# A change to a kernel

A Trainium2 kernel in Tile. Each change is traced through the code before it is run; then its result is given, and at the end why.

## The inputs

From the reference program:

~~~python
D_MODEL = 1024
BATCH = 1
SEQ = 1024
DEPTH = 1
CHUNK = 64
P_DIM = 256
SB_HEAD_DIM = 64
SB_WIDTH = 3 * D_MODEL // 8
SB_HEADS = SB_WIDTH // SB_HEAD_DIM
SB_QBLOCK = 128
ML_HEADS = 4
ML_WIDTH = 3 * D_MODEL // 8
ML_HEAD_DIM = ML_WIDTH // ML_HEADS
CONV_K = 4
SGU_WIDTH = D_MODEL - SB_WIDTH - ML_WIDTH
SGU_GROUPS = 4
SGU_GROUP_DIM = SGU_WIDTH // SGU_GROUPS
SGU_BLOCK = 128
IN_SPLITS = (SB_WIDTH, SB_WIDTH, SB_WIDTH, ML_WIDTH, ML_WIDTH, ML_WIDTH, ML_WIDTH, ML_HEADS, ML_HEADS, SGU_WIDTH, SGU_WIDTH)
N_IN = 3 * SB_WIDTH + 4 * ML_WIDTH + 2 * ML_HEADS + 2 * SGU_WIDTH
N_GROUPS = 4
EXPERTS_PER_GROUP = 8
N_EXPERTS = N_GROUPS * EXPERTS_PER_GROUP
TOP_K = 2
D_EXPERT = D_MODEL // 4
MOE_BLOCK = 512
EPS = 1e-6
kernel_name = "hymba_style_sb_mlstm_gmlp_hmoe_ple"
F32 = jnp.float32
~~~

The reference program's inputs, by name, type and shape:

~~~text
x: float32 [1, 1024, 1024]
p: float32 [1, 1, 1024, 256]
norm1_g: float32 [1, 1024]
w_in: float32 [1, 1024, 3208]
conv_w: float32 [1, 4, 768]
conv_b: float32 [1, 768]
igate_b: float32 [1, 4]
fgate_b: float32 [1, 4]
mnorm_g: float32 [1, 384]
sb_out_g: float32 [1, 384]
sgu_ln_g: float32 [1, 256]
sgu_ln_b: float32 [1, 256]
sgu_w: float32 [1, 4, 128, 128]
sgu_b: float32 [1, 4, 128]
sgu_out_g: float32 [1, 256]
w_out: float32 [1, 1024, 1024]
norm2_g: float32 [1, 1024]
router_gw: float32 [1, 1024, 4]
router_gb: float32 [1, 4]
router_ew: float32 [1, 1024, 32]
router_eb: float32 [1, 32]
w_gate: float32 [1, 32, 1024, 256]
w_up: float32 [1, 32, 1024, 256]
w_down: float32 [1, 32, 256, 1024]
ple_norm_g: float32 [1, 1024]
ple_gate_w: float32 [1, 1024, 1024]
ple_proj_w: float32 [1, 256, 1024]
final_g: float32 [1024]
~~~

## The kernel

This version passes the check below. Parts that the changes do not touch are left out, as marked.

~~~python
import math
from contextlib import ExitStack
import concourse.bass as bass
import concourse.tile as tile
from concourse import mybir
from concourse.bass import ds
from concourse.masks import make_identity
from concourse._compat import with_exitstack
F32 = mybir.dt.float32
F16 = mybir.dt.float16
I32 = mybir.dt.int32
AF = mybir.ActivationFunctionType
OP = mybir.AluOpType
AX = mybir.AxisListType
PSUM = bass.MemoryType.PSUM
DRAM = bass.MemoryType.DRAM
P = 128
S = 1024
D = 1024
NT = S // P
KT = D // P
EPS = 1e-6
SW = 64.0
ISW = 1.0 / SW
# ... lines 25 to 27 left out
HM = 4
DM = 96
WM = HM * DM
WU = 256
NG = 4
CQA, CKA, CVA = 0, 384, 768
CQB, CKB, CVB, COB = 1152, 1536, 1920, 2304
CUC = 2696
NE = 32
EPG = 8
DE = 256
CAP = 128
# ... lines 40 to 46 stand in the diff
                  sgu_ln_g, sgu_ln_b, sgu_w, sgu_b, sgu_out_g, w_out, norm2_g,
                  router_gw, router_gb, router_ew, router_eb, w_gate, w_up, w_down,
                  ple_norm_g, ple_gate_w, ple_proj_w, final_g, out, dbg=None, stop=99):
    nc = tc.nc
    dbg = dbg or {}
    def pool(c, name, bufs=1, side="left", space=None):
        kw = {"space": space} if space is not None else {"side": side, "reuse_waits": "tile"}
        return c.enter_context(tc.tile_pool(name=name, bufs=bufs, **kw))
    const = pool(ctx, "const")
    dram = pool(ctx, "dram", space=DRAM)
    ps = pool(ctx, "ps", 1, space=PSUM)
    small = pool(ctx, "small", 4)
    jk = const.tile([P, D], F16, name="jk")
    turn = {}
    def bank(which, name, dt=F32, n=512):
        i = turn.get(which, 0)
        turn[which] = i + 1
        b = which[i % len(which)]
        return ps.tile([P, n], dt, tag="b" + b, name=name)
# ... lines 66 to 70 left out
    def rsq(ms, n, cnt, name, tag):
        a = small.tile([P, n], F32, name=name + "a", tag=tag + "a")
        nc.vector.tensor_scalar(a, ms, 1.0 / cnt, EPS, op0=OP.mult, op1=OP.add)
        r = small.tile([P, n], F32, name=name + "r", tag=tag + "r")
        nc.gpsimd.tensor_tensor(r, a, nhalf[:, :n], op=OP.pow)
        return r
    def rnorm(src, n, name, tag):
        ms = small.tile([P, 1], F32, name=name, tag=tag + "m")
        nc.scalar.activation(jk[:, :n], src, AF.Square, accum_out=ms)
        return rsq(ms, 1, n, name, tag)
    def split(hi, lo, src, scale):
        nc.scalar.activation(hi, src, AF.Copy, scale=scale)
        nc.vector.scalar_tensor_tensor(lo, src, scale, hi, op0=OP.mult, op1=OP.subtract)
    def mm3(o, a, w, first, last):
        nc.tensor.matmul(o, a[0], w[0], start=first, stop=False)
        nc.tensor.matmul(o, a[0], w[1], start=False, stop=False)
        nc.tensor.matmul(o, a[1], w[0], start=False, stop=last)
# ... lines 88 to 90 left out
    ident = const.tile([P, P], F32, name="ident")
# ... lines 92 to 102 left out
    tri = const.tile([P, P], F16, name="tri")
# ... lines 104 to 106 left out
    ones = const.tile([P, P], F16, name="ones")
    nc.vector.memset(ones, 1.0)
    one1 = const.tile([P, 1], F32, name="one1")
    nc.vector.memset(one1, 1.0)
    gy = const.tile([P, D], F32, name="gy")
    COLS = const.tile([P, 4, NT, HM], F32, name="COLS")
    gates = const.tile([P, 2, NT, HM], F32, name="gates")
    vec = const.tile([P, 64], F32, name="vec")
    zqk = dram.tile([2 * WM, S], F32, name="zqk")
    zvb = dram.tile([S, HM * (DM + 1)], F32, name="zvb")
    zob = dram.tile([S, WM], F32, name="zob")
    zyc = dram.tile([S, WU], F32, name="zyc")
    mxd = dram.tile([NT * HM, P], F32, name="mxd")
# ... lines 120 to 125 stand in the diff
    hp = pool(cL, "hT")
# ... lines 127 to 133 stand in the diff
        wl = wp.tile([P, KT, NB], F16, name=name + "l", tag="wl")
        parts = []
        for k0 in range(0, KT, 2):
            st = wp.tile([P, 2, NB], F32, name=f"{name}s{k0}", tag="wst", bufs=3)
            o = 0
            for c0, cn in cols:
                nc.sync.dma_start(st[:, :, o:o + cn],
                                  w_in[0, k0 * P:(k0 + 2) * P, c0:c0 + cn].rearrange("(k q) n -> q k n", q=P))
                o += cn
            parts.append((wh[:, k0:k0 + 2, :n], wl[:, k0:k0 + 2, :n], st[:, :, :n]))
        return wh, wl, parts
    def split_w(W):
        lo = lambda h, l, st: nc.vector.scalar_tensor_tensor(l, st, SW, h, op0=OP.mult, op1=OP.subtract)
        for n, (h, l, st) in enumerate(W[2]):
            if n:
                lo(*W[2][n - 1])
            nc.scalar.activation(h, st, AF.Copy, scale=SW)
            yield
        lo(*W[2][-1])
    def proj(name, m, n, ops, halves=True):
        pz = bank("012", name)
        for k in range(KT):
            a, w = ops(k)
            mm3(pz[:m, :n], a, w, k == 0, k == KT - 1)
            if halves and k == KT // 2 - 1:
                yield None
        yield pz
    def projT(name, W, c0, m, half):
        sl = slice(half * 512, half * 512 + 512)
        return proj(name, m, 512, lambda k: ([w[:, k, c0:c0 + m] for w in W[:2]], (hTh[:, k, sl], hTl[:, k, sl])))
    def projN(name, W, n, t, halves=True):
        sl = slice(t * P, t * P + P)
        return proj(name, P, n, lambda k: ((hTh[:, k, sl], hTl[:, k, sl]), [w[:, k, :n] for w in W[:2]]), halves)
    cR = ExitStack()
# ... lines 168 to 179 stand in the diff
        sl = slice(half * 512, half * 512 + 512)
        if qp is not None:
            for q, R in ((0, A), (1, B)):
                nc.scalar.activation(QH[R, q, sl], qp[R], AF.Copy, scale=ISW)
            for q, R in ((0, A), (1, B)):
                nc.vector.scalar_tensor_tensor(QL[R, q, sl], qp[R], ISW, QH[R, q, sl], op0=OP.mult, op1=OP.subtract)
            yield
            for T in (QH, QL):
                nc.sync.dma_start(T[B, 0, sl], T[A, 0, sl])
                nc.sync.dma_start(T[A, 1, sl], T[B, 1, sl])
        else:
            for q, R in ((0, A), (1, B)):
                nc.scalar.activation(KS[R, q, sl], kp[R], AF.Copy, scale=ISW)
            for q, R, O in ((0, A, B), (1, B, A)):
                nc.vector.scalar_tensor_tensor(KS[O, q, sl], kp[R], ISW, KS[R, q, sl],
                                               op0=OP.mult, op1=OP.subtract)
    def proj_qk(j, W, QK, *halves):
        for half in halves:
# ... lines 198 to 204 stand in the diff
        g1 = xp.tile([P, D], F32, name="g1", bufs=1)
        vrow = xp.tile([64, P], F32, name="vrow", bufs=1)
        nc.vector.memset(vrow, 0.0)
        for t in range(NT):
            sl = slice(t * P, t * P + P)
            xt = xp.tile([P, D], F32, name=f"x{t}", tag="x")
            nc.sync.dma_start(xt, x[0, sl, :])
            if t == 0:
                nc.scalar.dma_start(g1, rows(norm1_g, D))
                WV = load_w("wv", [(CVA, WA)])
                for _ in split_w(WV):
                    pass
            if t == 1:
                W0 = load_w("w0", [(CQA, P), (CKA, P)])
                for _ in split_w(W0):
                    pass
            r = rnorm(xt, D, f"r1_{t}", "n1")
# ... lines 222 to 230 left out
            if t % 4 == 3:
                for mms, then in proj_qk(0, W0, QKS[0], t // 4):
                    *_, pz = mms
                    for _ in then(pz):
                        pass
# ... lines 236 to 239 left out
        for src, o, n in ((sb_out_g, 0, WA), (mnorm_g, WA, WM), (sgu_out_g, WA + WM, WU)):
            nc.gpsimd.dma_start(gy[:, o:o + n], rows(src, n))
        pv = bank("56", "pvec")
        nc.tensor.transpose(pv[:, :64], vrow, ident[:64, :64])
        nc.vector.tensor_copy(vec, pv[:, :64])
        nc.gpsimd.dma_start(lgb[:, 0], rows(sgu_ln_g, WU))
        nc.gpsimd.dma_start(lgb[:, 1], rows(sgu_ln_b, WU))
        sw = xp.tile([P, NG, P], F32, name="sw", bufs=1)
        nc.sync.dma_start(sw, sgu_w[0].rearrange("g t s -> t g s"))
        nc.vector.memset(sw[0:64, :, 64:128], 0.0)
        pt = bank("56", "psw")
# ... lines 251 to 257 stand in the diff
    def advance():
        for g in list(side):
            if next(g, side) is side:
                side.remove(g)
    def sgu(i):
        u, vt = uv[:, i, 0], uv[:, i, 1].rearrange("p (g d) -> p g d", g=NG)
        st = u2.tile([P, NG, 6], F32, name=f"st{i}", tag="st")
        mv = u2.tile([P, NG, 2], F32, name=f"mv{i}", tag="mv")
        for g in range(NG):
            nc.vector.bn_stats(st[:, g], vt[:, g])
            nc.vector.bn_aggr(mv[:, g], st[:, g])
        r = rsq(mv[:, :, 1], NG, 1.0, f"rs{i}", "sv")
        yield
        vn = u2.tile([P, NG, 64], F32, name=f"vn{i}", tag="vn")
        for g in range(NG):
# ... lines 273 to 303 left out
        live = []
# ... lines 305 to 318 left out
        nc.scalar.activation(zr, zr, AF.Exp, scale=-1.0)
# ... lines 320 to 337 left out
    def conv_out(pz, jj, half):
# ... lines 339 to 348 left out
        nc.vector.tensor_scalar(ca, cx_[:, 3:], cw(3), vec[:, 40 + jj:41 + jj], op0=OP.mult, op1=OP.add)
        nc.vector.scalar_tensor_tensor(ca, cx_[:, 2:2 + S], cw(2), ca, op0=OP.mult, op1=OP.add)
        yield
        for tp in (1, 0):
            nc.vector.scalar_tensor_tensor(ca, cx_[:, tp:tp + S], cw(tp), ca, op0=OP.mult, op1=OP.add)
        sg = ev.tile([P, S], F32, name=f"cs{jj}", tag="ca", bufs=3)
        nc.vector.tensor_scalar(sg, ca, -1.0, ZCLAMP, op0=OP.mult, op1=OP.min)
        yield
        nc.scalar.activation(sg, sg, AF.Exp)
        nc.scalar.activation(sg, sg, AF.Ln, bias=one1)
        nc.scalar.activation(sg, sg, AF.Exp, scale=-1.0)
        nc.gpsimd.tensor_tensor(ca, ca, sg, op=OP.mult)
        nc.sync.dma_start(zqk[jj * P:(jj + 1) * P, :], ca)
    def proj_conv(b, W):
        for j in range(3):
            for half in range(2):
                yield (projT(f"pc{3 * b + j}{half}", W, j * P, P, half),
# ... lines 366 to 379 stand in the diff
            nc.tensor.transpose(pt[:R, q * P:(q + 1) * P], gates[:, q].rearrange("p t h -> p (t h)"), ident)
        yield
        nc.vector.tensor_scalar(li, pt[:R, 0:P], gb[:, 0:1], None, op0=OP.add)
        nc.vector.tensor_scalar(lf, pt[:R, P:2 * P], gb[:, 1:2], None, op0=OP.add)
        nc.vector.tensor_scalar(ga, lf, -1.0, None, op0=OP.mult)
        nc.vector.tensor_tensor(ga, lf, ga, op=OP.min)
        yield
        nc.scalar.activation(ga, ga, AF.Exp)
        nc.scalar.activation(ga, ga, AF.Ln, bias=one1[:R])
        yield
        nc.vector.scalar_tensor_tensor(lf, lf, 0.0, ga, op0=OP.min, op1=OP.subtract)
        nc.vector.tensor_tensor_scan(m0, lf, li, -1e30, op0=OP.add, op1=OP.max)
        nc.vector.tensor_tensor_scan(ga, one1[:R].to_broadcast([R, P]), lf, 0.0, op0=OP.mult, op1=OP.add)
        yield
        pt = bank("012", "gre")
        nc.tensor.transpose(pt[0:1, 0:R], ga[:, P - 1:P], ident[:R, :R])
        nc.tensor.transpose(pt[0:1, R:2 * R], m0[:, P - 1:P], ident[:R, :R])
        yield
        be = mi[:, HM + R:2 * R + HM]
# ... lines 399 to 408 left out
        nc.vector.tensor_tensor(nm, ga, m0, op=OP.subtract)
# ... lines 410 to 413 left out
        nc.scalar.activation(e2, nm, AF.Exp, bias=gb[:, 3:4])
        nc.sync.dma_start(dcd, e2[:, P - 1:P])
        nc.scalar.activation(e3, m0, AF.Exp, scale=-1.0, bias=gb[:, 2:3])
# ... lines 417 to 422 left out
    class Step:
        def __init__(self, h, i):
            self.h, self.i, self.n = h, i, (i + 1) * P
        def scores(self):
            QH, QL, KS = QKS[self.h // 2]
# ... lines 428 to 455 left out
        def turned(self):
# ... lines 457 to 481 left out
        def finish(self):
            h, i = self.h, self.i
            nc.vector.tensor_reduce(ya[:, i, h * DA:(h + 1) * DA], self.pa.rearrange("p l d -> p d l"),
                                    axis=AX.X, op=OP.add)
# ... lines 486 to 493 left out
    def projections():
# ... lines 495 to 503 left out
        for _ in split_w(W):
            pass
        nxt, sp = None, []
        def run(groups, first):
            for g, (mms, then) in enumerate(groups):
                for pz in mms:
                    if pz is not None:
                        fresh.append(then(pz))
                    yield
                if g == first:
                    sp.append(split_w(nxt))
                    side.append(sp[0])
            for g in sp:
                for _ in g:
                    pass
# ... lines 519 to 525 stand in the diff
            W = nxt
    with tc.manual_schedule(engines=FOUR):
        todo = projections()
        NJ, NS, LAG = 88, HA * NT, 8
        steps = [Step(h, i) for h in range(HA) for i in (0, 7, 1, 6, 2, 5, 3, 4)]
        done = 0
        def stage(s, *fns):
            if 0 <= s < NS:
                for f in fns:
                    getattr(steps[s], f)()
        for s in range(NS + LAG):
            for g in fresh:
                if next(g, side) is not side:
                    side.append(g)
# ... lines 540 to 549 left out
            if done < want:
                next(todo)
                done += 1
            stage(s - 6, "values")
            while done < want:
                next(todo)
                done += 1
            stage(s - 4, "turned")
            stage(s, "scores")
        while side:
            advance()
# ... lines 561 to 566 stand in the diff
    wol = op_.tile([P, KT, D], F16, name="wol")
    g2 = op_.tile([P, D], F32, name="g2")
    wr = op_.tile([P, KT, 2, 36], F16, name="wr")
    rb = op_.tile([P, 36], F32, name="rb")
    cM = ExitStack()
    mp = pool(cM, "mp", 1, "right")
    m2 = pool(cM, "m2", 2, "right")
    DC = mp.tile([DM, NT, HM], F32, name="DC")
    Cst = mp.tile([DM, HM, DM + 1], F32, name="Cst")
    bc = lambda a, n: a.unsqueeze(2).to_broadcast([P, HM, n])
    v97 = lambda a: a[:, :HM * 97].rearrange("p (h d) -> p h d", d=97)
    class Rows:
        def __init__(self, c):
            self.c, self.sl = c, slice(c * P, c * P + P)
        def load_m(self):
            c, sl = self.c, self.sl
            self.qk = m2.tile([DM, 2 * HM, P], F32, name=f"qk{c}", tag="qk")
# ... lines 584 to 591 left out
        def load_o(self):
            t, sl = self.c, self.sl
            self.yc = o2.tile([P, WU], F32, name=f"ycl{t}", tag="ycl")
            nc.sync.dma_start(self.yc, zyc[sl, :])
            self.xt = o2.tile([P, D], F32, name=f"xr{t}", tag="xr")
            nc.sync.dma_start(self.xt, x[0, sl, :])
        def decay(self):
            for h in range(HM):
                nc.vector.scalar_tensor_tensor(self.WT[:, h], self.WT[:, h], COLS[:, 0, self.c, h:h + 1], wmask,
                                               op0=OP.add, op1=OP.min)
            nc.scalar.activation(self.WT, self.WT, AF.Exp)
        def scores(self):
            c, qk = self.c, self.qk
            pS = bank("2", f"pS{c}")
            for h in range(HM):
                nc.tensor.matmul(pS[:, h * P:(h + 1) * P], qk[:, HM + h], qk[:, h], start=True, stop=True)
            if c < NT - 1:
# ... lines 609 to 627 stand in the diff
                    nc.tensor.matmul(pi[:, h * 97:(h + 1) * 97], self.qk[:, h], Cst[:, h], start=True, stop=True)
                nc.vector.tensor_tensor(nd, v97(pi), bc(COLS[:, 2, c], DM + 1), op=OP.mult)
                nc.vector.tensor_tensor(nd, nd, v97(pn), op=OP.add)
            else:
                nc.vector.tensor_copy(nd, v97(pn))
            dn = small.tile([P, HM], F32, name=f"dn{c}", tag="dn")
            nc.vector.scalar_tensor_tensor(dn, nd[:, :, DM], -1.0, COLS[:, 3, c], op0=OP.mult, op1=OP.max)
            nc.vector.tensor_tensor(dn, dn, nd[:, :, DM], op=OP.max)
            rd = small.tile([P, HM], F32, name=f"rd{c}", tag="rd")
            nc.vector.reciprocal(rd, dn)
# ... lines 638 to 645 stand in the diff
                return
            pc = bank("3", f"pcs{c}")
            for h in range(HM):
                nc.tensor.matmul(pc[:DM, h * 97:(h + 1) * 97], self.kt[:, h * DM:(h + 1) * DM], self.vw[:, h],
                                 start=True, stop=True)
            if c == 0:
                nc.vector.tensor_copy(Cst, v97(pc[:DM]))
            else:
                for h in range(HM):
                    nc.vector.scalar_tensor_tensor(Cst[:, h], Cst[:, h], DC[:, c, h:h + 1], pc[:DM, h * 97:(h + 1) * 97],
# ... lines 656 to 664 stand in the diff
            self.yb = hf
            tap("y", lambda d: d[self.sl, WA:WA + WM], hf)
        def turned(self):
            t = self.c
            self.yT = o2.tile([P, 2, KT, P], F16, name=f"yT{t}", tag="yT")
            pts = []
            for a, y in enumerate((ya[:, t], self.yb)):
                pt = bank("67", f"yt{t}{a}")
                for b in range(3):
                    nc.tensor.transpose(pt[:, b * P:(b + 1) * P], y[:, b * P:(b + 1) * P], ident)
                nc.tensor.transpose(pt[:, 3 * P:], self.yc[:, a * P:(a + 1) * P], ident)
                pts.append(pt.rearrange("p (k t) -> p k t", t=P))
            for a, pt in enumerate(pts):
                split(self.yT[:, 0, 4 * a:4 * a + 4], self.yT[:, 1, 4 * a:4 * a + 4], pt, 1.0)
        def out_mm(self, nh):
            ns = slice(nh * 512, nh * 512 + 512)
            self.po = bank("01", f"po{self.c}{nh}")
            for j, k in enumerate(KMAP):
                mm3(self.po, (self.yT[:, 0, j], self.yT[:, 1, j]), (woh[:, k, ns], wol[:, k, ns]), j == 0, j == KT - 1)
        def residual(self, nh):
            t = self.c
            if nh == 0:
                self.h2 = o2.tile([P, D], F32, name=f"h2{t}", tag="h2")
            ns = slice(nh * 512, nh * 512 + 512)
            nc.vector.scalar_tensor_tensor(self.h2[:, ns], self.po, ISW, self.xt[:, ns], op0=OP.mult, op1=OP.add)
            if nh:
                nc.sync.dma_start(h2s[self.sl, :], self.h2)
                tap("h2", lambda d: d[self.sl, :], self.h2)
                self.r = rnorm(self.h2, D, f"ro{t}", "no")
        def normed(self):
            t = self.c
            nc.vector.scalar_tensor_tensor(self.xt, self.h2, self.r, g2, op0=OP.mult, op1=OP.mult)
            self.hl = o2.tile([P, 2, D], F16, name=f"hl{t}", tag="hl")
            nc.scalar.activation(self.hl[:, 0], self.xt, AF.Copy)
            eng = nc.vector if t == NT - 1 else nc.gpsimd
            eng.tensor_tensor(self.hl[:, 1], self.xt, self.hl[:, 0], op=OP.subtract)
# ... lines 701 to 707 stand in the diff
                    nc.tensor.transpose(pt[:, k * P:(k + 1) * P], self.hl[:, a, k * P:(k + 1) * P], identh)
                (nc.vector.tensor_copy if a else nc.scalar.copy)(self.hT[:, a], pt.rearrange("p (k t) -> p k t", t=P))
        def logits(self):
            t = self.c
            pr = bank("2", f"pr{t}")[:, :72].rearrange("p (a n) -> p a n", a=2)
            for k in range(KT):
                nc.tensor.matmul(pr.rearrange("p a n -> p (a n)"), self.hT[:, 0, k], wr[:, k].rearrange("p a n -> p (a n)"),
                                 start=(k == 0), stop=False)
                nc.tensor.matmul(pr[:, 0, :], self.hT[:, 1, k], wr[:, k, 0], start=False, stop=(k == KT - 1))
            ls = small.tile([P, 36], F32, name=f"ls{t}", tag="ls")
            nc.vector.tensor_reduce(ls, pr.rearrange("p a n -> p n a"), axis=AX.X, op=OP.add)
            lt = small.tile([P, 36], F32, name=f"lt{t}", tag="lt")
            nc.vector.scalar_tensor_tensor(lt, ls, ISW, rb, op0=OP.mult, op1=OP.add)
            tap("lg", lambda d: d[self.sl, :], lt)
            sm = self.sm = lambda n, name, dt=F32: small.tile([P, n], dt, name=f"{name}{t}", tag=name)
# ... lines 723 to 756 left out
        def slots(self):
# ... lines 758 to 777 left out
    T = [Rows(c) for c in range(NT)]
# ... lines 779 to 781 left out
    with tc.tile_pool(name="wos", bufs=2, side="right", reuse_waits="tile") as wos:
        for k0 in range(0, KT, 2):
            st = wos.tile([P, 2, D], F32, name=f"wos{k0}", tag="wos")
# ... lines 785 to 796 left out
        for a in range(4):
            nc.gpsimd.dma_start(tab.rearrange("(a q r) c -> a q r c", q=P, a=4)[a], fill)
    wi = op_.tile([P, 4], F32, name="wi")
    nc.gpsimd.iota(wi, pattern=[[-1, 4]], base=4, channel_multiplier=0, allow_small_or_imprecise_dtypes=True)
    ei = op_.tile([P, NE], F32, name="ei")
    nc.gpsimd.iota(ei, pattern=[[1, NE]], base=0, channel_multiplier=0, allow_small_or_imprecise_dtypes=True)
    vals = op_.tile([P, NT, 2, 4], I32, name="vals")
    for k in range(2):
        nc.gpsimd.iota(vals[:, :, k, 0], pattern=[[P, NT]], base=0, channel_multiplier=1)
        nc.gpsimd.iota(vals[:, :, k, 1], pattern=[[P, NT]], base=k * S, channel_multiplier=1)
    nc.gpsimd.memset(vals[:, :, :, 3:4], 0)
    vf32 = vals.bitcast(F32)
    Macc = op_.tile([P, NE], F16, name="Macc")
    nc.vector.memset(Macc, 0.0)
    sc = []
    o2 = pool(cM, "o2", 2, "right")
    T[0].load_o()
    T[1].load_o()
    def load_e(e, wg, wu, wd):
        g = []
        for a, w in enumerate((wg, wu)):
            st = wst.tile([P, KT, DE], F32, name=f"gst{e}{a}", tag="wst")
            nc.sync.dma_start(st, w.rearrange("(k q) n -> q k n", q=P))
            g.append(st)
# ... lines 821 to 863 stand in the diff
            self.e, self.tb, self.xg, self.g, self.wx, self.wd = e, tb, xg, g, wx, wd
            self.w = w
        def load(self):
            self.st = load_e(self.e, *self.w)
        def split_g(self, a):
            if a == 0:
                self.gw = [self.g.tile([P, KT, 2 * DE], F16, name=f"g{p_}{self.e}", tag=f"g{p_}") for p_ in "hl"]
            cs = slice(a * DE, (a + 1) * DE)
            split(self.gw[0][:, :, cs], self.gw[1][:, :, cs], self.st[0][a], SW)
        def split_d(self):
            self.dw = [self.wd.tile([P, 2, D], F16, name=f"d{p_}{self.e}", tag=f"d{p_}") for p_ in "hl"]
            split(self.dw[0], self.dw[1], self.st[1], SW)
        def gather(self):
            nc.gpsimd.indirect_dma_start(
                out=self.xg.rearrange("p a k n -> p (a k n)"), out_offset=None, in_=hn2s,
                in_offset=bass.IndirectOffsetOnAxis(ap=self.tb[:, 0:1], axis=0),
                bounds_check=S - 1, oob_is_err=False)
        def turned(self):
            self.xT = self.wx.tile([P, 2, KT, P], F16, name=f"xT{self.e}", tag="xT")
            for a in range(2):
                pt = bank("01", f"xt{self.e}{a}", F16, 1024)
                for k in range(KT):
                    nc.tensor.transpose(pt[:, k * P:(k + 1) * P], self.xg[:, a, k], identh)
                (nc.vector.tensor_copy if a else nc.scalar.copy)(self.xT[:, a], pt.rearrange("p (k t) -> p k t", t=P))
        def up(self):
            self.pg = bank("23", f"pg{self.e}")
            for k in range(KT):
                mm3(self.pg, (self.xT[:, 0, k], self.xT[:, 1, k]), (self.gw[0][:, k], self.gw[1][:, k]), k == 0, k == KT - 1)
        def act(self):
            sg_ = self.wx.tile([P, DE], F32, name=f"sgl{self.e}", tag="sgl")
            nc.scalar.activation(sg_, self.pg[:, :DE], AF.Silu, scale=ISW)
            self.hm = self.wx.tile([P, DE], F32, name=f"hm{self.e}", tag="hm")
            nc.vector.scalar_tensor_tensor(self.hm, self.pg[:, DE:], ISW, sg_, op0=OP.mult, op1=OP.mult)
        def hidden(self):
# ... lines 898 to 900 left out
            self.hT = self.wx.tile([P, 2, 2, P], F16, name=f"hT{self.e}", tag="hT")
            split(self.hT[:, 0], self.hT[:, 1], ph[:, :2 * P].rearrange("p (k t) -> p k t", t=P), 1.0)
        def down(self):
            self.pd = []
            for nh in range(2):
                ns = slice(nh * 512, nh * 512 + 512)
                pd = bank("56", f"pd{self.e}{nh}")
# ... lines 908 to 911 left out
        def scaled(self):
            self.yo = self.wx.tile([P, D], F32, name=f"yo{self.e}", tag="yo")
            for nh, pd in enumerate(self.pd):
                nc.scalar.activation(self.yo[:, nh * 512:nh * 512 + 512], pd, AF.Copy, scale=self.tb.bitcast(F32)[:, 2:3])
        def scatter(self):
            s_ = nc.gpsimd.indirect_dma_start(
                out=ys, out_offset=bass.IndirectOffsetOnAxis(ap=self.tb[:, 1:2], axis=0),
                in_=self.yo, in_offset=None, bounds_check=2 * S - 1, oob_is_err=False)
            if self.e != "o":
                for o in ysc:
                    tc.declare_no_dep(s_.ins, o.ins, reason="distinct rows")
                ysc.append(s_)
        def run(self):
            self.load()
            self.split_g(0)
            self.split_g(1)
            self.split_d()
# ... lines 929 to 966 stand in the diff
    over = nc.values_load(mxi, min_val=0, max_val=S)
    with tc.If(over > CAP):
        with tc.tile_pool(name="ovc", bufs=1, side="right") as ovc:
            with tc.For_i(0, NE) as e:
                with tc.For_i(1, S // CAP) as b:
                    n_e = nc.values_load(cnti[:, ds(e, 1)], min_val=0, max_val=S)
                    with tc.If(n_e > b * CAP):
                        tb = ovc.tile([P, 4], I32, name="tbo")
                        nc.gpsimd.dma_start(tb, tab.rearrange("(b q e) c -> b q e c", q=CAP, e=NE)[ds(b, 1), :, ds(e, 1), :]
                                            .rearrange("b q e c -> q (b e c)"))
                        xg = ovc.tile([P, 2, KT, P], F16, name="xgo")
# ... lines 978 to 992 stand in the diff
    def load_h3(t):
        h3 = hp3.tile([P, D], F32, name=f"h3{t}", tag="h3")
        nc.sync.dma_start(h3, h2s[t * P:(t + 1) * P, :])
        h3s.append(h3)
    nc.gpsimd.dma_start(fg, rows(final_g, D))
    nc.gpsimd.dma_start(g3, rows(ple_norm_g, D))
    E[0].gather()
    E[1].gather()
    with tc.manual_schedule(engines=FOUR):
        E[0].turned()
        for e in range(NE + 2):
# ... lines 1004 to 1007 left out
            if e:
                at_e(e + 1, "split_g", 0)
# ... lines 1010 to 1017 left out
            if e == NE - 2:
                pst = []
                for n in range(4):
                    st = wst.tile([P, KT, DE], F32, name=f"pgs{n}", tag="wst")
                    nc.sync.dma_start(st, ple_gate_w[0][:, n * DE:(n + 1) * DE].rearrange("(k q) n -> q k n", q=P))
                    pst.append(st)
# ... lines 1024 to 1026 left out
        for n in range(4):
            if n % 2 == 0:
                pg_.append([gpool.tile([P, KT, 2 * DE], F16, name=f"pg{a}{n}", tag=f"g{a}") for a in "hl"])
            cs = slice((n % 2) * DE, (n % 2 + 1) * DE)
            split(pg_[-1][0][:, :, cs], pg_[-1][1][:, :, cs], pst[n], SW)
    c4.close()
    g5 = pool(ctx, "g5", 2, "right")
    class Gate:
        def __init__(self, t):
            self.t, self.sl = t, slice(t * P, t * P + P)
        def load(self):
            t = self.t
# ... lines 1039 to 1044 stand in the diff
            for a in range(2):
                nc.vector.tensor_tensor(self.h3, self.h3, self.y0[:, a], op=OP.add)
            tap("h3", lambda d: d[self.sl, :], self.h3)
            self.r = rnorm(self.h3, D, f"rg{self.t}", "n3")
        def norm(self):
            self.hn = g5.tile([P, D], F32, name=f"hn{self.t}", tag="hn")
            nc.vector.scalar_tensor_tensor(self.hn, self.h3, self.r, g3, op0=OP.mult, op1=OP.mult)
        def turned(self):
            t = self.t
            self.hT = g5.tile([P, 2, KT, P], F16, name=f"h3T{t}", tag="h3T")
            for k0 in range(0, KT, 4):
                pt = bank("01", f"h3t{t}{k0}")
                for k in range(4):
                    nc.tensor.transpose(pt[:, k * P:(k + 1) * P], self.hn[:, (k0 + k) * P:(k0 + k + 1) * P], ident)
                split(self.hT[:, 0, k0:k0 + 4], self.hT[:, 1, k0:k0 + 4], pt.rearrange("p (k t) -> p k t", t=P), 1.0)
        def mm(self, nh):
            if nh == 0:
                self.gt = g5.tile([P, D], F32, name=f"gt{self.t}", tag="gt")
            self.pg = bank("2356", f"pgt{self.t}{nh}")
            for k in range(KT):
                mm3(self.pg, (self.hT[:, 0, k], self.hT[:, 1, k]), (pg_[nh][0][:, k], pg_[nh][1][:, k]), k == 0, k == KT - 1)
# ... lines 1066 to 1072 stand in the diff
            nc.vector.scalar_tensor_tensor(self.gt, self.h3, r, fg, op0=OP.mult, op1=OP.mult)
            nc.sync.dma_start(out[0, self.sl, :], self.gt)
    G = [Gate(t) for t in range(NT)]
    def at_g(t, f, *a):
        if 0 <= t < NT:
            getattr(G[t], f)(*a)
    G[0].load()
    G[1].load()
    with tc.manual_schedule(engines=FOUR):
        at_g(0, "add")
        at_g(0, "norm")
        at_g(0, "turned")
        at_g(1, "add")
        at_g(1, "norm")
        for t in range(NT + 1):
# ... lines 1088 to 1101 left out
def kernel(**inputs):
# ... lines 1103 to 1109 left out
    for name in _INS:
        a = _np.ascontiguousarray(inputs[name])
        arrays[f"in_{name}_dram"] = a
        args.append(nc.dram_tensor(f"in_{name}_dram", a.shape, _mybir.dt.from_np(a.dtype), kind="ExternalInput").ap())
    for i, (shape, dtype) in enumerate(_OUTS):
        dt = _mybir.dt.from_np(_np.dtype(dtype))
        args.append(nc.dram_tensor(f"out_{i}_dram", shape, dt, kind="ExternalOutput").ap())
# ... lines 1117 to 1121 left out
~~~

## The check

Each version is built for the chip and then run in the instruction-level simulator with its race detector on. The run must end, and the outputs must be finite and agree with the reference within bounds. A version can fail by a data race, a semaphore race, a deadlock, NaN or inf, wrong values, a read of memory that it has not written, or a refusal by the build. The simulator fills memory that was never written with NaN and refuses most reads of bytes that still belong to an earlier tile. Tile gives a tile its slot at its first write; tiles of one tag take their slots in the order in which the code first writes them, while other ready work may be reordered; a deadlock over slots is found when the kernel is built.

## Change 1, to the kernel above

~~~diff
--- before.py
+++ after.py
@@ -40,7 +40,7 @@
 BIG = 1 << 20
 ZCLAMP = 40.0
 NB = WM + 8
-NWST = 6
+NWST = 5
 FOUR = {mybir.EngineType.PE, mybir.EngineType.Activation, mybir.EngineType.DVE, mybir.EngineType.Pool}
 @with_exitstack
 def hybrid_kernel(ctx, tc, x, p, norm1_g, w_in, conv_w, conv_b, igate_b, fgate_b, mnorm_g, sb_out_g,
@@ -120,6 +120,7 @@
     dcd = dram.tile([NT * HM, 1], F32, name="dcd")
     hn2s = dram.tile([S, 2 * D], F16, name="hn2s")
     h2s = dram.tile([S, D], F32, name="h2s")
+    pps = dram.tile([S, D], F32, name="pps")
     tab = dram.tile([S * NE, 4], I32, name="tab")
     ys = dram.tile([2 * S, D], F32, name="ys")
     cL = ExitStack()
@@ -127,7 +128,6 @@
     hTh = hp.tile([P, KT, S], F16, name="hTh")
     hTl = hp.tile([P, KT, S], F16, name="hTl")
     wp = pool(cL, "wp", 2)
-    ev = pool(cL, "ev", 2)
     def load_w(name, cols):
         n = sum(c[1] for c in cols)
         wh = wp.tile([P, KT, NB], F16, name=name + "h", tag="wh")
@@ -168,12 +168,14 @@
     yap = pool(cR, "yap", 1, "right")
     ya = yap.tile([P, NT, WA], F32, name="ya")
     cA = ExitStack()
+    su = pool(cA, "su", 1, "right")
+    uv = su.tile([P, NT, 2, WU], F32, name="uv")
+    lgb = su.tile([P, 2, WU], F32, name="lgb")
+    swT = su.tile([P, NG, P], F32, name="swT")
+    qkp = pool(cA, "qkp", 1, "right")
+    at = pool(cA, "at", 2, "right")
     vp = pool(cA, "vp", 1, "right")
     V = vp.tile([P, NT, HA, 2, DA], F16, name="V")
-    lgb = vp.tile([P, 2, WU], F32, name="lgb")
-    swT = vp.tile([P, NG, P], F32, name="swT")
-    uv = vp.tile([P, NT, 2, WU], F32, name="uv")
-    qkp = pool(cA, "qkp", 2, "right")
     def qk_out(QK, qp, kp, half):
         QH, QL, KS = QK
         A, B = slice(0, 64), slice(64, 128)
@@ -198,7 +200,8 @@
             yield projT(f"pq{j}{half}", W, 0, P, half), lambda pz: qk_out(QK, pz, None, half)
             yield projT(f"pk{j}{half}", W, P, P, half), lambda pz: qk_out(QK, None, pz, half)
     def qk_tiles(j):
-        return [qkp.tile([P, 2, S], F16, name=f"{n}{j}", tag=n) for n in ("QH", "QL", "KS")]
+        return [qkp.tile([P, 2, S], F16, name=f"{n}{j}", tag=f"{n}{j % 2}") for n in ("QH", "QL", "KS")]
+    spare = qk_tiles(1)
     QKS = [qk_tiles(0)]
     with ExitStack() as cx:
         xp = pool(cx, "xp", 3, "right")
@@ -251,7 +254,7 @@
         for g in range(NG):
             nc.tensor.transpose(pt[:, g * P:(g + 1) * P], sw[:, g, :], ident)
         nc.vector.tensor_copy(swT, pt.rearrange("p (g t) -> p g t", t=P))
-    at = pool(cA, "at", 2, "right")
+    ev = pool(cL, "ev", 2)
     u2 = pool(cA, "u2", 2, "right")
     side = []
     fresh = []
@@ -366,14 +369,14 @@
                        lambda pz: conv_out(pz, 3 * b + j, half))
     def gate_rows():
         R = NT * HM
-        gr = vp.tile([R, 5, P], F32, name="gr")
+        gr = su.tile([R, 5, P], F32, name="gr")
         li, lf, ga, m0, nm = (gr[:, n] for n in range(5))
         e1, e2, e3 = lf, ga, m0
-        gb = vp.tile([R, 4], F32, name="gb")
+        gb = su.tile([R, 4], F32, name="gb")
         for n, b in ((0, igate_b), (1, fgate_b)):
             nc.sync.dma_start(gb[:, n:n + 1], bass.AP(tensor=b.tensor, offset=b.offset, ap=[[0, NT], [1, HM], [1, 1]]))
         nc.vector.memset(gb[:, 2:3], 0.5 * math.log(DM))
-        mi = vp.tile([1, 2 * R + HM], F32, name="mi")
+        mi = su.tile([1, 2 * R + HM], F32, name="mi")
         nc.vector.memset(mi[:, 0:HM], 0.0)
         pt = bank("012", "grt")
         for q in range(2):
@@ -519,7 +522,7 @@
             sp.clear()
         for n, job in enumerate(jobs):
             if n in (0, 3):
-                QKS.append(qk_tiles(len(QKS)))
+                QKS.append(qk_tiles(2) if n else spare)
             groups = job[2](W)
             nxt = load_w(*jobs[n + 1][:2]) if n + 1 < len(jobs) else None
             yield from run(groups, 0 if nxt else -1)
@@ -561,6 +564,7 @@
     cA.close()
     cL.close()
     wst = pool(ctx, "wst", NWST)
+    gpool = pool(ctx, "gpool", 2)
     cO = ExitStack()
     op_ = pool(cO, "op", 1, "right")
     woh = op_.tile([P, KT, D], F16, name="woh")
@@ -609,19 +613,19 @@
                 pk = bank("3", f"pkt{c}")
                 for h in range(HM):
                     nc.tensor.transpose(pk[:, h * DM:(h + 1) * DM], qk[:, HM + h], ident[:DM, :DM])
-            self.Pm = m2.tile([P, HM, P], F32, name=f"Pm{c}", tag="Pm")
+            self.Pm = m2.tile([P, HM, P], F32, name=f"Pm{c}", tag="Pm", bufs=1)
             nc.vector.tensor_tensor(self.Pm, pS.rearrange("p (h t) -> p h t", t=P), self.WT, op=OP.mult)
             if c < NT - 1:
-                self.kt = m2.tile([P, HM * DM], F32, name=f"kt{c}", tag="kt")
+                self.kt = m2.tile([P, HM * DM], F32, name=f"kt{c}", tag="kt", bufs=1)
                 nc.scalar.activation(self.kt, pk[:, :HM * DM], AF.Copy)
-                self.vw = m2.tile([P, HM, DM + 1], F32, name=f"vw{c}", tag="vw")
+                self.vw = m2.tile([P, HM, DM + 1], F32, name=f"vw{c}", tag="vw", bufs=1)
                 nc.gpsimd.tensor_tensor(self.vw, self.va, bc(COLS[:, 1, c], DM + 1), op=OP.mult)
         def reads(self):
             c = self.c
             pn = bank("4", f"pn{c}")
             for h in range(HM):
                 nc.tensor.matmul(pn[:, h * 97:(h + 1) * 97], self.Pm[:, h], self.va[:, h], start=True, stop=True)
-            nd = m2.tile([P, HM, DM + 1], F32, name=f"nd{c}", tag="nd")
+            nd = m2.tile([P, HM, DM + 1], F32, name=f"nd{c}", tag="nd", bufs=1)
             if c:
                 pi = bank("5", f"pi{c}")
                 for h in range(HM):
@@ -638,8 +642,9 @@
             self.hh = m2.tile([P, HM, DM], F32, name=f"hh{c}", tag="hh")
             nc.vector.tensor_tensor(self.hh, nd[:, :, 0:DM], bc(rd, DM), op=OP.mult)
             tap("hb_raw", lambda d: d[self.sl, :].rearrange("q (h d) -> q h d", d=DM), self.hh)
-            self.sq = m2.tile([P, HM, DM], F32, name=f"jkm{c}", tag="jkm")
-            nc.gpsimd.tensor_tensor(self.sq, self.hh, self.hh, op=OP.mult)
+            self.ms = small.tile([P, HM], F32, name=f"msm{c}", tag="ms4")
+            for h in range(HM):
+                nc.scalar.activation(jk[:, :DM], self.hh[:, h], AF.Square, accum_out=self.ms[:, h:h + 1])
         def state(self):
             c = self.c
             if c == NT - 1:
@@ -656,9 +661,7 @@
                                                    op0=OP.mult, op1=OP.add)
         def gated(self):
             c, hh = self.c, self.hh
-            ms = small.tile([P, HM], F32, name=f"msm{c}", tag="ms4")
-            nc.vector.tensor_reduce(ms, self.sq, axis=AX.X, op=OP.add)
-            r = rsq(ms, HM, DM, f"rm{c}", "nm")
+            r = rsq(self.ms, HM, DM, f"rm{c}", "nm")
             hf = hh.rearrange("p h d -> p (h d)")
             nc.vector.tensor_tensor(hf, hf, self.sg, op=OP.mult)
             nc.vector.tensor_tensor(hh, hh, bc(r, DM), op=OP.mult)
@@ -701,7 +704,7 @@
             nc.sync.dma_start(hn2s[self.sl, :], self.hl.rearrange("p a n -> p (a n)"))
         def hidden(self):
             t = self.c
-            self.hT = o2.tile([P, 2, KT, P], F16, name=f"h2T{t}", tag="h2T")
+            self.hT = o2.tile([P, 2, KT, P], F16, name=f"h2T{t}", tag="h2T", bufs=1)
             for a in range(2):
                 pt = bank("67", f"h2t{t}{a}", F16, 1024)
                 for k in range(KT):
@@ -821,43 +824,6 @@
         st = wst.tile([P, 2, D], F32, name=f"dst{e}", tag="wst")
         nc.sync.dma_start(st, wd.rearrange("(k q) n -> q k n", q=P))
         return g, st
-    def at_(c, f, *a):
-        if 0 <= c < NT:
-            getattr(T[c], f)(*a)
-    with tc.manual_schedule(engines=FOUR):
-        at_(0, "decay")
-        for s in range(NT + 5):
-            at_(s - 3, "residual", 1)
-            at_(s, "scores")
-            at_(s - 1, "turned")
-            at_(s - 2, "out_mm", 0)
-            at_(s - 3, "normed")
-            at_(s - 5, "slots")
-            at_(s, "reads")
-            at_(s - 4, "hidden")
-            at_(s - 2, "residual", 0)
-            at_(s - 2, "out_mm", 1)
-            at_(s, "state")
-            at_(s, "gated")
-            at_(s + 1, "decay")
-            at_(s - 4, "logits")
-            at_(s + 2, "load_m")
-            at_(s + 2, "load_o")
-    cnt = const.tile([1, NE], F32, name="cnt")
-    mxi = const.tile([1, 1], I32, name="mxi")
-    cnti = const.tile([1, NE], I32, name="cnti")
-    pcn = bank("2", "pcn")[:, :NE]
-    nc.tensor.matmul(pcn, ones, Macc, start=True, stop=True)
-    nc.vector.tensor_copy(cnt, pcn[0:1])
-    mxc = const.tile([1, 1], F32, name="mxc")
-    nc.vector.tensor_reduce(mxc, cnt, axis=AX.X, op=OP.max)
-    nc.vector.tensor_copy(cnti, cnt)
-    nc.vector.tensor_copy(mxi, mxc)
-    tabs = const.tile([P, NE, 4], I32, name="tabs")
-    nc.gpsimd.dma_start(tabs, tab[0:P * NE].rearrange("(q e) c -> q e c", e=NE))
-    cM.close()
-    cO.close()
-    cR.close()
     ysc = []
     class Expert:
         def __init__(self, e, w, tb, xg, g, wx, wd):
@@ -929,38 +895,98 @@
             self.gather()
             for f in (self.turned, self.up, self.act, self.hidden, self.down, self.scaled, self.scatter):
                 f()
-    gp = pool(ctx, "gp", 1, "right")
-    pps = gp.tile([P, NT, D], F32, name="pps")
-    gpool = pool(ctx, "gpool", 2, "right")
-    hp3 = pool(ctx, "hp3", 3, "right")
-    fg = hp3.tile([P, D], F32, name="fg", bufs=1)
-    g3 = hp3.tile([P, D], F32, name="g3", bufs=1)
-    E = [Expert(e, (w_gate[0, e], w_up[0, e], w_down[0, e]), tabs[:, e], None, gpool, None, None) for e in range(NE)]
+    E = [Expert(e, (w_gate[0, e], w_up[0, e], w_down[0, e]), None, None, gpool, None, None) for e in range(NE)]
     pst = wst.tile([P, 2, D], F32, name="pjs", tag="wst")
     nc.sync.dma_start(pst, ple_proj_w[0].rearrange("(k q) n -> q k n", q=P))
     E[0].load()
     E[1].load()
-    with tc.tile_pool(name="pj", bufs=2, side="right", reuse_waits="tile") as pj:
-        pw = gpool.tile([P, 2, 2, D], F16, name="pj", tag="gh")
-        pw = (pw[:, 0], pw[:, 1])
-        split(pw[0], pw[1], pst, SW)
+    pw = gpool.tile([P, 2, 2, D], F16, name="pj", tag="gh")
+    def ple_proj(t):
+        pt_ = o2.tile([P, 2 * P], F32, name=f"pp{t}", tag="ycl")
+        nc.sync.dma_start(pt_, p[0, 0, t * P:(t + 1) * P, :])
+        ptr = bank("4", f"ptr{t}")
+        for k in range(2):
+            nc.tensor.transpose(ptr[:, k * P:(k + 1) * P], pt_[:, k * P:(k + 1) * P], ident)
+        pT = o2.tile([P, 2, 2, P], F16, name=f"pT{t}", tag="ycl")
+        split(pT[:, 0], pT[:, 1], ptr[:, :2 * P].rearrange("p (k t) -> p k t", t=P), 1.0)
+        yield
+        po_ = o2.tile([P, D], F32, name=f"ppo{t}", tag="h2")
+        for nh in range(2):
+            ns = slice(nh * 512, nh * 512 + 512)
+            pd = bank("01", f"ppd{t}{nh}")
+            for k in range(2):
+                mm3(pd, (pT[:, 0, k], pT[:, 1, k]), (pw[:, 0, k, ns], pw[:, 1, k, ns]), k == 0, k == 1)
+            nc.scalar.activation(po_[:, ns], pd, AF.Copy, scale=ISW)
+        nc.sync.dma_start(pps[t * P:(t + 1) * P, :], po_)
+        yield
+    def ple_all():
+        g = [ple_proj(t) for t in range(NT)]
+        next(g[0])
         for t in range(NT):
-            sl = slice(t * P, t * P + P)
-            pt_ = pj.tile([P, 256], F32, name=f"pp{t}", tag="pp")
-            nc.sync.dma_start(pt_, p[0, 0, sl, :])
-            ptr = bank("4", f"ptr{t}")
-            for k in range(2):
-                nc.tensor.transpose(ptr[:, k * P:(k + 1) * P], pt_[:, k * P:(k + 1) * P], ident)
-            pT = pj.tile([P, 2, 2, P], F16, name=f"pT{t}", tag="pT")
-            split(pT[:, 0], pT[:, 1], ptr[:, :2 * P].rearrange("p (k t) -> p k t", t=P), 1.0)
-            for nh in range(2):
-                ns = slice(nh * 512, nh * 512 + 512)
-                pd = bank("56", f"ppd{t}{nh}")
-                for k in range(2):
-                    mm3(pd, (pT[:, 0, k], pT[:, 1, k]), (pw[0][:, k, ns], pw[1][:, k, ns]), k == 0, k == 1)
-                nc.scalar.activation(pps[:, t, ns], pd, AF.Copy, scale=ISW)
-    E[0].split_g(0)
-    E[0].split_g(1)
+            if t + 1 < NT:
+                next(g[t + 1])
+            next(g[t])
+            yield
+    def at_(c, f, *a):
+        if 0 <= c < NT:
+            getattr(T[c], f)(*a)
+    with tc.manual_schedule(engines=FOUR):
+        at_(0, "decay")
+        ple = ple_all()
+        for s in range(NT + 5):
+            at_(s - 3, "residual", 1)
+            at_(s, "scores")
+            at_(s - 1, "turned")
+            if s == 3:
+                split(pw[:, 0], pw[:, 1], pst, SW)
+            at_(s - 2, "out_mm", 0)
+            at_(s - 3, "normed")
+            if s >= NT + 3:
+                next(ple)
+                next(ple)
+            at_(s - 5, "slots")
+            at_(s, "reads")
+            at_(s - 4, "hidden")
+            at_(s - 2, "residual", 0)
+            at_(s - 2, "out_mm", 1)
+            at_(s, "state")
+            at_(s, "gated")
+            at_(s + 1, "decay")
+            if s >= NT + 1:
+                next(ple)
+            at_(s - 4, "logits")
+            at_(s + 2, "load_m")
+            at_(s + 2, "load_o")
+            if s == 5:
+                E[0].split_g(0)
+            if s == 6:
+                E[0].split_g(1)
+        for _ in ple:
+            pass
+    cnt = const.tile([1, NE], F32, name="cnt")
+    mxi = const.tile([1, 1], I32, name="mxi")
+    cnti = const.tile([1, NE], I32, name="cnti")
+    pcn = bank("2", "pcn")[:, :NE]
+    nc.tensor.matmul(pcn, ones, Macc, start=True, stop=True)
+    nc.vector.tensor_copy(cnt, pcn[0:1])
+    mxc = const.tile([1, 1], F32, name="mxc")
+    nc.vector.tensor_reduce(mxc, cnt, axis=AX.X, op=OP.max)
+    nc.vector.tensor_copy(cnti, cnt)
+    nc.vector.tensor_copy(mxi, mxc)
+    tabs = const.tile([P, NE, 4], I32, name="tabs")
+    nc.gpsimd.dma_start(tabs, tab[0:P * NE].rearrange("(q e) c -> q e c", e=NE))
+    cM.close()
+    cO.close()
+    cR.close()
+    hp3 = pool(ctx, "hp3", 3, "right")
+    fg = hp3.tile([P, D], F32, name="fg", bufs=1)
+    g3 = hp3.tile([P, D], F32, name="g3", bufs=1)
+    c4 = ExitStack()
+    xgp = pool(c4, "xgp", 1, "right")
+    NX = 3
+    xgs = [xgp.tile([P, 2, KT, P], F16, name=f"xg{i}") for i in range(NX)]
+    for xg in xgs:
+        nc.vector.memset(xg, 0.0)
     def at_e(e, f, *a):
         if 0 <= e < NE:
             getattr(E[e], f)(*a)
@@ -978,15 +1004,9 @@
                         nc.gpsimd.memset(xg, 0.0)
                         sq = lambda w: w[0, ds(e, 1)].rearrange("o k n -> (o k) n")
                         Expert("o", (sq(w_gate), sq(w_up), sq(w_down)), tb, xg, ovc, ovc, ovc).run()
-    c4 = ExitStack()
-    xgp = pool(c4, "xgp", 1, "right")
     wx = pool(c4, "wx", 2, "right")
-    NX = 3
-    xgs = [xgp.tile([P, 2, KT, P], F16, name=f"xg{i}") for i in range(NX)]
-    for xg in xgs:
-        nc.gpsimd.memset(xg, 0.0)
     for e in range(NE):
-        E[e].xg, E[e].wx, E[e].wd = xgs[e % NX], wx, wx
+        E[e].tb, E[e].xg, E[e].wx, E[e].wd = tabs[:, e], xgs[e % NX], wx, wx
     E[0].split_d()
     E[1].split_g(0)
     h3s = []
@@ -1039,6 +1059,8 @@
             if t >= 3:
                 load_h3(t)
             self.h3 = h3s[t]
+            self.pq = g5.tile([P, D], F32, name=f"pq{t}", tag="pq", bufs=3)
+            nc.sync.dma_start(self.pq, pps[self.sl, :])
             self.y0 = g5.tile([P, 2, D], F32, name=f"y0{t}", tag="y0", bufs=3)
             nc.sync.dma_start(self.y0, ys.rearrange("(k s) n -> s k n", k=2)[self.sl])
         def add(self):
@@ -1066,7 +1088,7 @@
         def gate(self, nh):
             ns = slice(nh * 512, nh * 512 + 512)
             nc.scalar.activation(self.gt[:, ns], self.pg, AF.Tanh, scale=0.5 * ISW)
-            nc.vector.scalar_tensor_tensor(self.gt[:, ns], self.gt[:, ns], 1.0, pps[:, self.t, ns], op0=OP.add, op1=OP.mult)
+            nc.vector.scalar_tensor_tensor(self.gt[:, ns], self.gt[:, ns], 1.0, self.pq[:, ns], op0=OP.add, op1=OP.mult)
             nc.vector.scalar_tensor_tensor(self.h3[:, ns], self.gt[:, ns], 0.5, self.h3[:, ns], op0=OP.mult, op1=OP.add)
         def out(self):
             r = rnorm(self.h3, D, f"rf{self.t}", "n4")
~~~

### Trace

1. Diff, in order.
 - `NWST` 6→5 for tag `wst`. A DRAM tile `pps` [1024,1024] F32 replaces the SBUF one.
 - `ev` opens later, still on the left. `su` takes `uv`, `lgb`, `swT`, `gr`, `gb`, `mi`. `at` opens before `vp`.
 - `qkp` goes to one buffer with tags `{n}{j % 2}`. `spare = qk_tiles(1)` is made early.
 - `gpool` moves left, after `wst`.
 - `Pm`, `kt`, `vw`, `nd` and `h2T` get `bufs=1`. `self.sq` becomes `self.ms`, from four ACT Squares.
 - The Rows loop moves after `E[0].load()`. `ple_proj` and `ple_all` are threaded through it, using `o2` tags `ycl` and `h2`, and banks "4" and "01".
 - `split(pw...)` runs at s == 3, `E[0].split_g` at s == 5 and 6.
 - `xgs` are made earlier and cleared on VectorE. `tb` is filled in later. `self.pq` is loaded in Gate.load and read in gate.

2. Are the qk tags still one live tile each? The tags are QH0 for j=0, QH1 for j=1 and QH0 for j=2. The third is appended at job n=3, and its slot waits for the readers of j=0. Before, there were two rotating slots, giving the same reuse distance. `spare` is the j=1 tile, appended at n=0, so `QKS[1]` is right.

3. Pool order. The right stack is yap, su, qkp, at, vp, then xp, which closes with `cx`, then u2. The left stack is const and small, which stay open, then hp, wp, ev, closed by `cL` before wst and gpool. The nesting holds. Large pools shrink or trade places, and the full total cannot be formed from the printed lines.

4. Single-buffered row tiles. `scores(s)` writes Pm, kt and vw; `reads(s)` reads Pm; `state(s)` reads kt and vw, all within trip s. `scores(s+1)` follows them in code on every engine. `nd` is written and finished with in `reads(s)` (`self.hh` copies out of it). `hT` is written in `hidden(t)` at s=t+4 and read in `logits(t)` in the same trip, before `hidden(t+1)`. Nothing waits on later work.

5. `self.ms`: ACT writes `jk[:, :DM]` (F16) and four accumulator columns, each `[P,1]`. `gated` passes all four to `rsq` with cnt DM. These are the same sums that the reduce formed, and every column is written before the read.

6. wst slots: E[0].load takes 3 tiles after `pjs` takes 1, then E[1].load asks for 3, making 7 against 5. Two DMAs wait for `split(pw..., pst)` at s=3. Could they hold up `load_m` on sync? FOUR lists PE, Activation, DVE and Pool, not SP, so ready loads on sync may go ahead of them. This does not close a cycle on the printed lines.

7. How many `next(ple)` calls run? s=9 gives 1, s=10 gives 1, s=11 gives 2+1, s=12 gives 2+1: 8 in all. `ple_all` yields 8 times, so no StopIteration escapes. Each `ple_proj` is advanced twice and has two yields.

8. Tag `ycl` with two slots: the order is pp0, pT0, pp1, pT1, pp2. Let pp0 be in A and pT0 in B. pp1 takes A after pp0's transposes. pT1 needs ptr1, so pp1 is already fully read and A is free. pp2 takes B after the ppd0 matmuls. Bytes: pp is 256·4=1024, pT is 512·2=1024, yc is 1024. yc7 is read by `turned(7)` at s=8, before pp0 at s=9. No wait here points forward.

9. Tag `h2` with two slots at s=9: h2_6 is finished by `normed(6)` in the same trip, and h2_7 is begun by `residual(7,0)`. ppo0 takes h2_6's slot. That is fine.

10. Banks "01". `bank` alternates on the counter for the string "01", and each bank tag has one buffer. In trip s=9 the code order at the end is:
 - `at_(s - 2, "residual", 0)`: DVE reads po70.
 - `at_(s - 2, "out_mm", 1)`: PE writes po71.
 - state, gated and decay do nothing, as s=9 is out of range.
 - `next(ple)`: g[0] first half, g[1] first half, then g[0] second half, which asks for `bank("01", "ppd00")` and `bank("01", "ppd01")`.
 - `at_(s - 4, "logits")` for t=5.

 Let po71 be call n−1. ppd00 is call n, in po70's bank; ppd01 is call n+1, in po71's bank. This holds whatever the starting parity, since nothing between the two calls takes "01".

11. Who frees po71? Its only reader is `residual(7,1)`: `nc.vector.scalar_tensor_tensor(self.h2[:, ns], self.po, ...)`, called by `at_(s - 3, "residual", 1)` at s=10. In code order it comes after everything of s=9. So the ppd01 matmul on PE waits for a DVE instruction of the next trip.

12. Does DVE reach it? On DVE, `logits(5)` of s=9 stands ahead: `nc.vector.tensor_reduce(ls, pr.rearrange(...))`. It reads `pr5`, made by PE matmuls written after `next(ple)`, hence behind the ppd01 matmuls in PE's order. The block is `tc.manual_schedule(engines=FOUR)`, with PE and DVE both listed, so each keeps the written order. The Trainium skill's TensorE page agrees that matmuls themselves stay in program order; only weight loads are pulled ahead.

13. The cycle is therefore: PE ppd01 → needs the release of po71 → DVE `residual(7,1)` → behind DVE `ls5` → needs the PE `logits(5)` matmuls → behind PE ppd01. Could ppd01 take another place? Tag `b0` or `b1` is fixed by the counter and `ps` has one buffer, so no. In the steady loop this does not arise: `residual(t-1,1)` opens the trip, before `out_mm(t,1)` takes that bank. Trip s=9 is the first where a fourth "01" request comes before that opening.

14. Remaining places. pw is split at s=3, before ppd at s=9, and its gh slot is 8 KiB, as for the gate weights. E[0].split_g takes the other gh slot. `xgs` are cleared before the gathers. `tb` is set before `E[0].gather()`. `pq` is loaded from the tracked DRAM tile `pps`, whose eight row blocks are all written by ple. `pq` with 3 buffers matches y0. No operand is illegal: ptr, in PSUM, is read by ACT and DVE only.

15. Weighing. The one fault found is the bank-slot cycle at s=9. It is fixed by the written order and found while slots are assigned, so it precedes any simulated value. The doubts left are an unseen space total and how strictly the manual schedule holds PE and DVE to written order. The forecast is a deadlock reported by the build.

Verdict before the run: it deadlocks (chance of passing: 9 in 100).

### Result

The version deadlocked.

~~~text
DeadlockException: Deadlock detected!
Tile gh1_7107 (needed by I-7109, InstActivation from kernel.py::82) is waiting for a slot of tag 'gh' of pool 'gpool' (bufs=2); all of that tag's slots are held by gh0_5694, pj_4765.
Tile pp2_6562 (needed by I-6563, InstDMACopy from kernel.py::906) is waiting for a slot of tag 'ycl' of pool 'o2' (bufs=2); all of that tag's slots are held by pT0_6427, pT1_6435.
Tile ppd01_6447 (needed by I-6448, InstMatmult from kernel.py::85) is waiting for a slot of tag 'b1' of pool 'ps' (bufs=1); all of that tag's slots are held by po71_6397.
If the tiles on a line above must be live at the same time, raise bufs= for their tag or give some of them another tag.
  line 1139, in kernel: with _tile.TileContext(nc) as tc:
~~~

## Trying a fix

Steps 10 to 13 hold: `ppd01_6447` waits for tag `b1`, held by `po71_6397`, whose reader `residual(7,1)` comes one trip later. `pp2_6562`, blocked by `pT0_6427` and `pT1_6435`, and `gh1_7107`, blocked by `pj_4765`, follow. The first projection must start after that reader.

~~~diff
--- before.py
+++ after.py
@@ -953,5 +953,5 @@
             at_(s, "gated")
             at_(s + 1, "decay")
-            if s >= NT + 1:
+            if s >= NT + 2:
                 next(ple)
             at_(s - 4, "logits")
~~~

Trip s=10 opens with `residual(7,1)`, so both "01" banks have their last `po` readers written before `ppd00` and `ppd01`. Trips 10 to 12 now advance `ple` 1, 3 and 3 times; the closing loop takes the eighth row. `pT0`, `pT1` and `pj` are then released in order. The remaining risk is a hidden fault: the unseen space total, or five `wst` slots with four E[0] and E[1] tiles live across the overflow branch. Chance of passing: 83 in 100.

The patched version deadlocked.

~~~text
DeadlockException: Deadlock detected!
Tile h33_10289 (needed by I-10290, InstDMACopy from kernel.py::1015) is waiting for a slot of tag 'h3' of pool 'hp3' (bufs=3); all of that tag's slots are held by h30_10055, h31_10057, h32_10059.
Tile gsto0_7004 (needed by I-6947, BassTileConditionalBlock from kernel.py::994) is waiting for a slot of tag 'wst' of pool 'wst' (bufs=5); only 3 of that tag's slots are held (by dst0_4757, dst1_4763, gst11_4761), but this control-flow block can't start until as many are free as its body uses.
If the tiles on a line above must be live at the same time, raise bufs= for their tag or give some of them another tag.
  line 1139, in kernel: with _tile.TileContext(nc) as tc:
~~~

### A second try, on top of the first

The bank cycle is gone; a second fault that it hid now shows. The block `tc.If(over > CAP)` loads `gsto0_7004`, `gsto1` and `dsto` through `load_e`, so it needs three free `wst` slots at its start. `dst0_4757`, `dst1_4763` and `gst11_4761` hold three of five, leaving two. Their splits are `E[0].split_d`, `E[1].split_d` and `E[1].split_g(1)`. The first writes a `wx` tile, and `wx` opens after `ovc` closes; the others are likely in the expert loop. Thus the block waits for work behind itself, and `h33_10289` waits with the later phase. `NWST = 5` set it off: six slots left three. A repair must supply three staging tiles. Putting them in `ovc` keeps the smaller `wst`, which the row phase shares with `gpool`, `op` and `o2`.

~~~diff
--- before.py
+++ after.py
@@ -816,11 +816,11 @@
     T[0].load_o()
     T[1].load_o()
-    def load_e(e, wg, wu, wd):
+    def load_e(e, wg, wu, wd, sp=wst, tags=("wst", "wst", "wst")):
         g = []
         for a, w in enumerate((wg, wu)):
-            st = wst.tile([P, KT, DE], F32, name=f"gst{e}{a}", tag="wst")
+            st = sp.tile([P, KT, DE], F32, name=f"gst{e}{a}", tag=tags[a])
             nc.sync.dma_start(st, w.rearrange("(k q) n -> q k n", q=P))
             g.append(st)
-        st = wst.tile([P, 2, D], F32, name=f"dst{e}", tag="wst")
+        st = sp.tile([P, 2, D], F32, name=f"dst{e}", tag=tags[2])
         nc.sync.dma_start(st, wd.rearrange("(k q) n -> q k n", q=P))
         return g, st
@@ -831,5 +831,6 @@
             self.w = w
         def load(self):
-            self.st = load_e(self.e, *self.w)
+            own = (self.g, ("og", "ou", "od")) if self.e == "o" else ()
+            self.st = load_e(self.e, *self.w, *own)
         def split_g(self, a):
             if a == 0:
~~~

The overflow body now takes no `wst` slot, so the three held slots cannot keep it from starting, and the later splits follow. `ovc` grows by three 8 KiB tiles to about 63 KiB per partition, after `cM`, `cO` and `cR` have closed; with `wst` 40, `gpool` 32, `hp3` 20 and `xgp` 12 KiB that should fit. The remaining risk is another wait in the left-out expert loop with five slots, or a later fault not yet reached. Chance of passing: 82 in 100.

The patched version passed the check.

The run bears out both repairs together, in the check alone; the patched version was not run on a chip. The bank repair drops the advance of `ple` in trip 9, and the closing loop makes up for it. The staging repair keeps `NWST = 5` and spends 24 KiB in `ovc`. "The first projection must start after that reader" is too strong: only the `ppd01` matmuls wait for it, and other banks might also serve. "four E[0] and E[1] tiles live" was three in the second message. Placing two splits in the expert loop was a guess at left-out lines.

## Why change 1 failed

Two rules decide. PE and DVE, both in `FOUR`, keep their written order, so a bank's last reader may not stand behind work that waits for that bank's next tile. And, as the second message states, a control-flow block starts only when as many slots are free as its body uses; having its splits free slots one by one inside does not help.

Before the change the projection ran after the row loop, outside the manual schedule and in banks 5 and 6, so no row tile stood half read in its banks. Six `wst` slots leave three free beside the three staging tiles that the second message names, which is what the overflow body uses. `E[0].split_d` could not free one earlier, since its output lies in `wx`, a pool opened after `ovc` has closed.

On a chip. The build stops while the instructions are being ordered, so no program exists and nothing reaches a chip.

On a chip. The build stops while the instructions are being ordered, so no program exists and nothing reaches a chip.

The trace in hindsight. Steps 10 to 13 decided the first deadlock, and they hold. Step 6 is false in "Two DMAs wait for `split(pw..., pst)` at s=3": of 7 tiles on 5 slots, gst11 takes the slot that pjs frees at s=3, and dst1 waits for `E[0].split_g(0)` at s=5. It also stopped at the row loop and never counted `wst` slots at the overflow block, where the second deadlock arose. So step 15's "The one fault found" left one fault unseen. The doubt about how strictly the manual schedule holds PE and DVE is settled by the reported cycle. No run reported a lack of space.

To carry over. When work that takes PSUM tiles of a single-buffer tag is inserted into a manually ordered software-pipelined loop, list every request for that tag in the trip. Check that the previous holder's last reader, and everything that must run before it in its own engine's order or for its data, needs no work that stands behind the new request in the requesting engine's order. When a slot count is cut, also count the slots whose tiles cannot be released before each control-flow block, and check that the rest cover all that its body uses.
